# A change to a kernel

A Trainium2 kernel in raw Bass. Each change is traced through the code before it is run; then its result is given, and at the end why.

## The inputs

From the reference program:

~~~python
D_MODEL = 1024
BATCH = 1
SEQ = 256
DEPTH = 2
N_MEM = 256
N_MIXERS = 2
D_MIX = D_MODEL
ML_HEADS = 4
ML_HEAD_DIM = 192
ML_WIDTH = ML_HEADS * ML_HEAD_DIM
ML_CHUNK = 64
RG_WIDTH = 768
RG_BLOCKS = 8
RG_BLOCK_DIM = RG_WIDTH // RG_BLOCKS
RG_CONV = 4
RG_C = 8.0
XA_HEADS = 4
XA_HEAD_DIM = 64
XA_WIDTH = XA_HEADS * XA_HEAD_DIM
PEER_HEADS = 8
PEER_KEYS = 128
PEER_EXPERTS = PEER_KEYS * PEER_KEYS
PEER_HALF = 128
PEER_QDIM = 2 * PEER_HALF
PEER_TOPK = 16
PEER_TOK_BLOCK = 128
DN_ALPHA = (2 * DEPTH) ** 0.25
DN_BETA = (8 * DEPTH) ** -0.25
LN_EPS = 1e-5
N_A = (DEPTH + 1) // 2
N_B = DEPTH // 2
ML_IN = 4 * ML_WIDTH + 2 * ML_HEADS + XA_WIDTH
RG_IN = 2 * RG_WIDTH + XA_WIDTH
A_PATTERNS = ((128, 1), (512, 4), (2048, 16))
A_GROUPS = 3
A_HEADS = 8
A_HEAD_DIM = 64
A_WIDTH = A_HEADS * A_HEAD_DIM
A_BLOCK = 128
M_HEADS = 16
M_Q_LORA = 256
M_KV_LORA = 128
M_NOPE = 64
M_ROPE = 32
M_V = 64
M_WIDTH = M_HEADS * M_V
ROPE_THETA = 10000.0
Q_BLOCK = 128
REL_BUCKETS = 32
def setup_inputs(seed=0):
    out = dict(first_inputs(seed))
    for name, value in second_inputs(seed + 1).items():
        if name != "x":
            out[name + "_2"] = value
    return out
def setup_inputs(seed=0):
    import zlib
    import numpy as np
    out = dict(_drawn_inputs(seed))
    spreads = {}
    factors = {'mlstm_norm_g': 8.0,
     'rglru_conv_b': 7.681,
     'rglru_b_a': 8.0,
     'rglru_b_x': 8.0,
     'ln1_b': 3.42,
     'peer_w_q': 7.468,
     'peer_subkeys': 7.425,
     'peer_u': 8.0,
     'peer_v': 7.449,
     'ln2_b': 3.536,
     'b_ada_2': 8.0,
     'norm_g_2': 8.0,
     'q_norm_g_2': 8.0,
     'kv_norm_g_2': 8.0,
     'rel_bias_2': 3.685,
     'final_norm_g_2': 5.678}
    for name, (base, spread) in spreads.items():
        noise = np.random.default_rng([zlib.crc32(name.encode()), seed]).standard_normal(out[name].shape)
        drawn = base * np.exp(spread * noise) if base else spread * noise
        out[name] = __import__('jax').numpy.asarray(drawn.astype(out[name].dtype))
    for name, factor in factors.items():
        out[name] = (out[name] * factor).astype(out[name].dtype)
    return out
~~~

## The kernel

This version passes the check below. Parts that the changes do not touch are left out, as marked.

~~~python
from contextlib import contextmanager
from itertools import islice
import concourse.bass as bass
import numpy as np
from concourse import mybir
F32 = mybir.dt.float32
I32 = mybir.dt.int32
U32 = mybir.dt.uint32
ALU = mybir.AluOpType
ACT = mybir.ActivationFunctionType
AX = mybir.AxisListType
P = 128
T = 256
# ... lines 14 to 24 left out
RG_G, RG_B = 8, 96
# ... lines 26 to 36 left out
LA_H, LA_NOPE, LA_ROPE, LA_V = 16, 64, 32, 64
LA_QK = LA_NOPE + LA_ROPE
# ... lines 39 to 55 left out
class Signal:
    def __init__(self, nc, name):
        self.sem = nc.alloc_semaphore(name)
        self.total = 0
    def claim(self, n):
        at = self.total
        self.total += n
        return at
class Chain:
    def __init__(self, eng, sem):
        self.eng, self.sem, self.base, self.steps = eng, sem, 0, 0
    def __call__(self, ins):
        self.steps += 1
        ins.then_inc(self.sem, 1)
        self.eng.wait_ge(self.sem, self.base + self.steps)
    @contextmanager
    def loop(self, count, per_turn):
        before = self.base + self.steps
        with self.eng.Fori(0, count) as i:
# ... lines 75 to 89 left out
        ktiles = sum(p[3] for p in parts)
        pieces = []
        if len(parts) == 1:
            w, row0, rows, k = parts[0]
            if k == 1:
                h = rows // 2
                pieces = [(w, row0 + i * h, h, 1, 0, i * h) for i in range(2)]
            else:
                h = k // 2
                pieces = [(w, row0, rows, h, 0, 0), (w, row0 + h * rows, rows, k - h, h, 0)]
        else:
            at = 0
            for w, row0, rows, k in parts:
                pieces.append((w, row0, rows, k, at, 0))
                at += k
        run = Run(self.total, count, cols, [(*p, col0) for p in pieces], ktiles)
        run.hold, self.hold = self.hold, None
        run.small_loads, self.small_loads = self.small_loads, None
        self.runs.append(run)
        self.total += count
        return run
def groups(eng, run, body):
    n, end = run.first, run.first + run.count
    while n < end and (n % RING or n < RING):
        body(n, n - run.first, n % RING, n // RING)
        n += 1
    turns = (end - n) // RING
    if turns >= 2:
        with eng.Fori(0, turns) as i:
            for s in range(RING):
                body(n + i * RING + s, (n - run.first) + i * RING + s, s, n // RING + i)
        n += turns * RING
    while n < end:
        body(n, n - run.first, n % RING, n // RING)
        n += 1
def program(nc, a, out, parts=None):
    place = [((nc.sbuf_base + 63) // 64) * 64]
    names = [0]
    def sb(shape, dt=F32, name="t"):
        names[0] += 1
        size = int(np.prod(shape[1:])) * 4
        t = nc.alloc_sbuf_tensor_at(f"{name}_{names[0]}", list(shape), dt, offset=place[0])
        place[0] += (size + 63) // 64 * 64
        assert place[0] <= nc.sbuf_usable_end, (name, place[0])
        return t
    def sig(name):
        return Signal(nc, name)
    psum = nc.alloc_psum_tensor("psum", [P, 8, 512], F32)
    ident = sb([P, P], name="ident")
    ones = sb([P, T], name="ones")
    iota16 = sb([P, PE_TOP], name="iota16")
    top = nc.sbuf_usable_end // 64 * 64 - 4 * 1024
    head_rows = nc.alloc_sbuf_tensor_at("head_rows", [ML_H, ML_H, P], F32, offset=top)
    causal_t = nc.alloc_sbuf_tensor_at("causal_t", [P, T], F32, offset=top + 2048)
    zeros = nc.alloc_sbuf_tensor_at("zeros", [P, T], F32, offset=top + 3072)
    causal = sb([P, T], name="causal")
    c_col = sb([P, KD], name="c")
    c_act = sb([P, KD], name="silu_c")
    exchange = sb([P, P], name="exchange")
    cosn = sb([P, 2, NT, HALF_ROPE], name="cos_sin")
    mod_cols = sb([P, DEPTH, 3, KD], name="norm_gain_shift_scale_columns")
    rms_st, rms_mv = sb([P, 2, 6], name="rms_stats"), sb([P, 2], name="rms_mean_var")
    rms_var, rms_tmp, rms_sd = (sb([P, 1], name=n) for n in ("rms_mean_square", "rms_step", "rms_inverse"))
    rms_diag = sb([P, P], name="rms_inverse_on_diagonal")
    ring = sb([P, RING, SLOT], name="ring")
    x = sb([P, NT, D], name="x")
    xT = sb([P, KD, T], name="xT")
    memT = sb([P, KD, T], name="memT")
    phase_start = place[0]
    second_start = phase_start - KD * T * 4
    weights = Weights(ring)
    landed = [sig(f"weights_landed_{s}") for s in range(RING)]
    half_done = [sig("products_half_0"), sig("products_half_1")]
    bank_read = [[sig(f"bank_{s}_{half}_read") for half in range(2)] for s in range(RING)]
    met = sig("stage_met")
    params_in = sig("params_landed")
    x_in, mem_in = sig("x_landed"), sig("mem_landed")
    condition_in, condition_ready = sig("condition_landed"), sig("condition_ready")
    x_turned, x_copied, mem_turned, mem_copied = (sig(n) for n in (
        "input_x_turned", "input_x_turns_on_chip", "mem_turned", "mem_turns_on_chip"))
# ... lines 170 to 175 stand in the diff
    gates_read = sig("gate_products_read")
    rel_in = sig("bias_tables_landed")
    rel_ready, rel_read, angles_ready = sig("bias_rows_ready"), sig("bias_rows_read"), sig("angles_ready")
    gates_reduced = sig("gate_exponents_reduced")
    gates_exped = sig("gate_exponentials_ready")
    scored = sig("scores_ready")
    biased = sig("biased_scores_and_max_ready")
    exped = sig("probabilities_ready")
    turned = sig("probabilities_transposed")
    copied = sig("transposed_probabilities_on_chip")
    attended = sig("attended_values_ready")
    gated = sig("gated_values_on_chip")
    latents_normed, key_ropes_in = sig("latents_normed"), sig("rotated_keys_spread")
    latents_turned, latents_copied = sig("latents_turned"), sig("turned_latents_on_chip")
    roped = sig("queries_rotated")
    mix_ready, mix_turned, mix_copied = sig("mix_of_tile_ready"), sig("mix_turned"), sig("turned_mix_on_chip")
    columns_turned, columns_ready = sig("gate_columns_turned"), sig("gate_columns_on_chip")
    sigmoid_ready = sig("output_sigmoid_ready")
    final_normed = sig("tile_of_output_ready")
    normed = sig("attention_output_written")
    stored = sig("output_stored")
    scratch_sem = sig("bias_rows_in_dram")
    skew_sem = sig("bias_tiles_landed")
    routed = sig("experts_chosen")
    gathered = [sig(f"expert_rows_landed_{s}") for s in range(ROWS)]
    keys_ranked, gates_weighed = sig("keys_ranked"), sig("gate_weights_ready")
    tile_var, tile_root, tile_normed = sig("tile_variance_ready"), sig("tile_root_ready"), sig("tile_normed")
    side_done, side_read = sig("unit_on_tensor_made"), [sig(f"unit_in_bank_{b}_read") for b in range(8)]
    first_norm_in = sig("first_norm_gain_and_shift_landed")
    norm_loaded, rg_loaded = sig("norm_gain_and_shift_landed"), sig("gate_matrices_landed")
    mod_summed = sig("modulation_partial_sums_ready")
    mod_cols_in, sums_read = sig("modulation_columns_landed"), sig("expert_sums_read")
    last_part = sig("last_product_first_part")
    rms_ready, rms_rooted, rms_inverted = sig("mean_square_ready"), sig("mean_square_rooted"), sig("rms_inverse_ready")
    rms_diagonal, rms_turned, h_ready = sig("rms_diagonal_ready"), sig("scaled_x_turned"), sig("layer_input_ready")
    channels_in = sig("channel_parameters_landed")
    lam_ready, lam_exped, past_kept = sig("lam_ready"), sig("lam_exped"), sig("last_inputs_kept")
    convolved, mixed, recurred = sig("inputs_convolved"), sig("cross_attention_written"), sig("states_gated")
    r_ready, i_ready, y_ready = sig("r_ready"), sig("i_ready"), sig("decay_exponents_ready")
    decayed, square_ready, rooted = sig("decays_ready"), sig("squares_ready"), sig("roots_ready")
    dotted = sig("dots_with_u")
    coefs = sig("coefficients_ready")
    added = sig("rows_of_v_added")
    key_scores = sig("key_scores_ready")
    key_scores_read = sig("key_scores_read")
    ada_in, ada_summed = sig("first_modulation_weights_landed"), sig("first_modulation_summed")
    ada_reduced, ada_added = sig("first_modulation_reduced"), sig("first_modulation_row_written")
    bias_landed, mod_stored = sig("b_ada_landed"), sig("modulation_row_in_dram")
    dve_chain_sem = nc.alloc_semaphore("vector_step")
    act_chain_sem = nc.alloc_semaphore("scalar_step")
    pool_chain_sem = nc.alloc_semaphore("pool_step")
    stages = []
    def stage(**engines):
        stages.append(engines)
    chains = {}
    def bank(slot, half):
        return psum[:, 2 * slot + half, :]
    def half_products(out, run, slot, half, kind, operand, blocks):
        w = weights.view(slot, run.ktiles, run.cols)
        ks = [(k, operand(k), k == 0, k == run.ktiles - 1) for k in range(run.ktiles)]
        if kind == "tokens":
            return [(out[:, 0:run.cols], o[:, half * P:(half + 1) * P], w[0:o.shape[0], k, :], first, last)
                    for k, o, first, last in ks]
        if kind == "row":
            c = run.cols // 2
            return [(out[0:1, 0:c], o, w[:, k, half * c:(half + 1) * c], first, last) for k, o, first, last in ks]
        return [(out[0:width, at:at + T], w[:, k, c0:c0 + width], o, first, last)
                for h, at, c0, width in blocks if h == half for k, o, first, last in ks]
    def product(pe, jobs, halves=(0, 1)):
        for run, kind, operand, blocks in jobs:
            def body(n, g, slot, turn, run=run, kind=kind, operand=operand, blocks=blocks):
                pe.wait_ge(landed[slot].sem, (turn + 1) * 32)
                for half in halves:
                    if not isinstance(n, int) or n >= RING:
                        pe.wait_ge(bank_read[slot][half].sem, turn)
                    for o, l, r, first, end in half_products(bank(slot, half), run, slot, half, kind, operand, blocks):
                        last = pe.matmul(o, l, r, start=first, stop=end)
                    last.then_inc(half_done[half].sem, 1)
            groups(pe, run, body)
    def read_out(eng, half, run, fn):
        def body(n, g, slot, turn):
            eng.wait_ge(half_done[half].sem, n + 1)
            fn(g, bank(slot, half)).then_inc(bank_read[slot][half].sem, 1)
        groups(eng, run, body)
    def read_both(eng, run, fn):
        def body(n, g, slot, turn):
            for half in range(2):
                eng.wait_ge(half_done[half].sem, n + 1)
                fn(g, half, bank(slot, half)).then_inc(bank_read[slot][half].sem, 1)
        groups(eng, run, body)
    def at(g, width):
        return bass.ds(g * width, width)
    def transpose_stage(pairs):
        base, base_out = moved.claim(len(pairs)), moved_out.claim(len(pairs))
        def tensor(pe):
            for j, (src, dst) in enumerate(pairs):
                rows = dst.shape[0]
                if j >= 8:
                    pe.wait_ge(moved_out.sem, base_out + j - 7)
                for t in range(NT):
                    last = pe.transpose(psum[0:rows, j % 8, t * P:(t + 1) * P], src(t), ident[:, :])
                last.then_inc(moved.sem, 1)
        def vector(dve):
            for j, (src, dst) in enumerate(pairs):
                dve.wait_ge(moved.sem, base + j + 1)
                dve.tensor_copy(dst, psum[0:dst.shape[0], j % 8, 0:T]).then_inc(moved_out.sem, 1)
# ... lines 282 to 307 left out
    def layer_norm_stage(gain, shift, beside={}):
# ... lines 309 to 311 left out
        a0, d0 = to_act.claim(1), to_dve.claim(1)
# ... lines 313 to 335 left out
    def rms_norm(src, dst, width, gain, sq, ss):
        a0, d0 = to_act.claim(1), to_dve.claim(1)
# ... lines 338 to 396 left out
    def load_mod_cols(eng, layer):
        eng.wait_ge(mod_stored.sem, 16 * (layer + 1))
        with nc.allow_non_contiguous_dma("small parameters"):
            eng.dma_start(mod_cols[:, layer, 0, :], a["norm_g_2"][layer].rearrange("(k p) -> p k", p=P))\
                .then_inc(mod_cols_in.sem, 16)
            for i in range(2):
                eng.dma_start(mod_cols[:, layer, 1 + i, :],
                              a["mod_scratch"][layer][i * D:(i + 1) * D].rearrange("(k p) -> p k", p=P))\
                    .then_inc(mod_cols_in.sem, 16)
    def load_mod_rows(eng, dst):
        eng.wait_ge(mod_stored.sem, 16)
        for i, src in enumerate((a["norm_g_2"][0], a["mod_scratch"][0][0:D], a["mod_scratch"][0][D:2 * D])):
            eng.dma_start(dst[:, i * P:(i + 1) * P], src.rearrange("(k p) -> k p", p=P)).then_inc(mod_cols_in.sem, 16)
# ... lines 410 to 414 left out
    def attention_stage(steps, scale, soft, prob, prob_t, small, beside=(), extra=None):
        n = len(steps)
        s0, b0, e0, t0, c0, o0, w0 = (q.claim(n) for q in (scored, biased, exped, turned, copied, attended, normed))
# ... lines 418 to 488 left out
        def vector(dve):
# ... lines 490 to 495 left out
            for j in range(n):
# ... lines 497 to 500 left out
                split = steps[j].get("split", lambda s: s)
                v(dve.tensor_tensor_reduce(
                    out=split(soft[:, j % 2, 0:w]), in0=split(bank_s(j)[:, 0:w]), in1=steps[j]["bias"], scale=scale,
# ... lines 504 to 511 left out
            def copy(j):
                w = steps[j]["width"]
                act.wait_ge(turned.sem, t0 + j + 1)
                if j >= 2:
                    act.wait_ge(attended.sem, o0 + j - 1)
                act.copy(prob_t[:, j % 2, 0:w], bank_t(j)[:, 0:w]).then_inc(copied.sem, 1)
                for i in complete[j]:
                    at_, g, half, _, read = halves[i]
                    act.wait_ge(half_done[half].sem, at_ + 1)
                    read(act, g, half, psum[:, 6 + half, :]).then_inc(bank_read[at_ % RING][half].sem, 1)
# ... lines 522 to 550 left out
    scratch_sem.claim(16)
# ... lines 552 to 649 left out
    def copy_input(eng, copy, which):
        for b in which:
            eng.wait_ge(x_turned.sem, b + 1)
# ... lines 653 to 661 left out
    def load_params(loads):
        params_in.claim(16 * len(loads))
# ... lines 664 to 683 left out
    class Modulation:
        def __init__(self, layer):
# ... lines 686 to 689 left out
            self.first = mod_summed.claim(6)
            bias_landed.claim(16)
            self.need = bias_landed.total
            mod_stored.claim(16)
# ... lines 694 to 736 left out
    class FirstModulation:
        def __init__(self, layer, weights_at):
# ... lines 739 to 742 left out
            bias_landed.claim(16)
            self.need = bias_landed.total
            mod_stored.claim(16)
# ... lines 746 to 799 left out
    def kv_jobs(layer, kmT, vm):
# ... lines 801 to 805 left out
        def scalar(act, both=False):
            read = read_both if both else lambda act, run, fn: read_out(act, 0, run, lambda g, b: fn(g, 0, b))
            read(act, rk, lambda g, h, b: act.copy(kmT[:, h, :], b[:, 0:T]))
            read(act, rv, lambda g, h, b: act.copy(vm[:, h, :], b[:, 0:XA_W]))
        def vector(dve):
            read_out(dve, 1, rk, lambda g, b: dve.tensor_copy(kmT[:, 1, :], b[:, 0:T]))
            read_out(dve, 1, rv, lambda g, b: dve.tensor_copy(vm[:, 1, :], b[:, 0:XA_W]))
        return jobs, scalar, vector
    def residual_product(parts, cols, operand):
# ... lines 815 to 817 left out
        def vector(dve):
            read_both(dve, run, lambda g, t, b: dve.scalar_tensor_tensor(
# ... lines 820 to 822 left out
    def mlstm_layer(layer):
        place[0] = phase_start
        w = a["mlstm_w_in"][layer // 2]
        qkT = sb([RG_B, 16, T], name="qkT")
# ... lines 827 to 877 left out
        a0, d0 = to_act.claim(2), to_dve.claim(2)
        def vector(dve):
# ... lines 880 to 886 left out
            read_out(dve, 1, rg, lambda g, b: dve.tensor_copy(xqT[:, :, :], two(b, P)))
# ... lines 888 to 918 left out
        def scalar(act):
# ... lines 920 to 931 left out
            read_out(act, 0, rg, gates)
# ... lines 933 to 939 left out
            for i in range(4):
                read_both(act, qk[i], lambda g, half, b, i=i: act.copy(qkT[:, 4 * i + 2 * half:4 * i + 2 * half + 2, :],
# ... lines 942 to 956 left out
        s0, b0, e0, w0, v0 = (q.claim(n) for q in (scored, biased, exped, normed, attended))
        a1, d1 = to_act.claim(1), to_dve.claim(1)
# ... lines 959 to 962 left out
        def o_read(eng, g, t):
            n = ro.first + g
            eng.wait_ge(bank_read[n % RING][t].sem, n // RING + 1)
        def tail_tensor(pe):
# ... lines 967 to 976 left out
            def scores(h):
                if h >= 2:
                    pe.wait_ge(normed.sem, w0 + h - 1)
                for s, off, width in spans:
                    for d in range(2):
                        last = pe.matmul(psum[:, h % 2, off:off + width], qkT[:, 8 + 2 * h + d, s * P:(s + 1) * P],
                                         qkT[:, 2 * h + d, s * P:T], start=(d == 0), stop=(d == 1))
# ... lines 984 to 1117 left out
        def out_product(pe, t, columns=(0, 1)):
            pe.wait_ge(mix_copied.sem, 2 * t + 2)
            for g in columns:
                n = r_out.first + g
                pe.wait_ge(landed[n % RING].sem, (n // RING + 1) * 32)
                if t == 0:
                    o_read(pe, g, 1)
                for o, l, r, first, end in half_products(out_bank(g, t), r_out, n % RING, t, "tokens",
                                                         lambda k: mixT[:, k, :], None):
                    last = pe.matmul(o, l, r, start=first, stop=end)
                last.then_inc(half_done[t].sem, 1)
                if t == 0 and g == 0:
                    turn_mix(pe, 1)
# ... lines 1131 to 1143 left out
        keep["first_end"] = (out_product, residual, all_read, first_read, tail_tensor, tail_vector, tail_scalar)
    keep = {}
    bias = nc.alloc_sbuf_tensor_at("bias_tiles", [P, DA_H, DA_G * T], F32, offset=second_start)
    skew_sem.claim(16 * DA_H)
# ... lines 1148 to 1158 left out
    def middle():
# ... lines 1160 to 1169 left out
        out_product, residual, out_read, first_read, tail_tensor, tail_vector, tail_scalar = keep.pop("first_end")
# ... lines 1171 to 1286 left out
        k0, kr0, ku0, i0 = (q.claim(C) for q in (key_scores, key_scores_read, keys_ranked, routed))
        a0, e0, w0 = (q.claim(C) for q in (gates_reduced, gates_exped, gates_weighed))
        d0, c0, ad0 = dotted.claim(slots), coefs.claim(slots // PAIR), added.claim(slots)
        g0 = [gathered[s].claim(16 * len(range(s, slots, ROWS))) for s in range(ROWS)]
# ... lines 1291 to 1324 left out
        done_at, read_at_bank, before = {}, {}, {}
# ... lines 1326 to 1414 left out
        def tensor(pe):
# ... lines 1416 to 1451 left out
            def block_used(ins, n, left):
                if left < 2:
                    ins.then_inc(half_done[1 - left].sem, 1)
                elif left < 4:
# ... lines 1456 to 1572 left out
            def out_products(t):
                pe.wait_ge(recurred.sem, t + 1)
                outs = [take(("out", t, half)) for half in range(2)]
                for i, run in enumerate(rout[t]):
# ... lines 1577 to 1582 left out
                    for at_ in range(2 * run.ktiles):
# ... lines 1584 to 1589 left out
                        elif kt == 1:
# ... lines 1591 to 1696 left out
            out_product(pe, 0)
# ... lines 1698 to 1704 left out
            out_product(pe, 1, (0,))
# ... lines 1706 to 1714 left out
            out_product(pe, 1, (1,))
# ... lines 1716 to 1750 left out
        x0 = exped.claim(NT)
# ... lines 1752 to 2267 left out
        b0 = biased.claim(NT)
        keep["stream"] = dict(pool=pool, tensor=tensor, vector=vector, scalar=scalar)
        weights.hold = (added.sem, ad0 + slots - 3)
    def second_layer(layer):
# ... lines 2272 to 2312 left out
        l0, lt0, lc0 = latents_normed.claim(1), latents_turned.claim(2), latents_copied.claim(2)
# ... lines 2314 to 2331 left out
        before = keep.pop("stream") if layer == 0 else keep.pop("layer_end")
# ... lines 2333 to 2367 left out
        def scalar(act):
            before["scalar"](act)
            if mod:
                mod.load_bias(act)
            rms_root(act, j0 + 1)
            rms_on_diagonal(act, j0 + 1)
            for g in range(rv_.count):
                n = rv_.first + g
                act.wait_ge(half_done[0].sem, n + 1)
                act.copy(vt[:, 0, at(g, 512)], value_bank(n, 0)).then_inc(bank_read[n % RING][0].sem, 1)
            load_norms(act)
            read_both(act, rz, lambda g, half, b: act.activation(az[:, 2 * half:2 * half + 2, :], two(b), ACT.Silu))
            for run, dst, first in rqk:
                read_out(act, 0, run, lambda g, b: act.copy(dst[:, first:first + 2, :], two(b)))
            if mod:
                mod.store(act)
            read_both(act, rc, lambda g, t, b: act.copy(lat[:, t, :], b[:, 0:416]))
            s1(act)
            s2(act)
            read_both(act, rmz, lambda g, half, b: act.activation(mz[:, 4 * g + 2 * half:4 * g + 2 * half + 2, :], two(b),
                                                                  ACT.Silu))
            if mod:
                load_mod_cols(act, 1)
        turned_at = 4 * layer
        def vector(dve):
            before["vector"](dve)
            rms_inverse(dve, j0 + 1)
            for half in range(2):
                dve.wait_ge(rms_turned.sem, turned_at + half + 1)
                ins = modulate(dve, j0 + 1, psum[:, 6 + half, :], half)
            ins.then_inc(h_ready.sem, 1)
            read_out(dve, 1, rv_, lambda g, b: dve.tensor_copy(vt[:, 1, at(g, 512)], b))
            if mod:
                mod.multiply(dve, 0)
            for i, (run, dst, first) in enumerate(rqk):
                if mod and i + 1 < len(rqk):
                    mod.multiply(dve, i + 1)
                if mod:
                    mod.add_bias(dve, i)
                read_out(dve, 1, run, lambda g, b: dve.tensor_copy(dst[:, first + 2:first + 4, :], two(b)))
            v = chains["vector"]
            dve.wait_ge(params_in.sem, need_norms)
            for t in range(NT):
                dve.wait_ge(bank_read[rc.first % RING][t].sem, rc.first // RING + 1)
            v1(dve)
            v2(dve)
            for t in range(NT):
                k1, k2 = (lat[:, t, 384 + i * HALF_ROPE:384 + (i + 1) * HALF_ROPE].unsqueeze(1) for i in range(2))
                r1, r2 = (rp[:, t, i * HALF_ROPE:(i + 1) * HALF_ROPE].unsqueeze(1) for i in range(2))
                ins = rope(dve, v, tmp_k, k1, k2, r1, r2, cosn[:, 0, t, :], cosn[:, 1, t, :], 1)
                if t == 0:
                    v(ins)
            ins.then_inc(latents_normed.sem, 1)
            for i, c in enumerate((slice(0, 2), slice(2, 3))):
                dve.wait_ge(latents_turned.sem, lt0 + i + 1)
                dve.tensor_copy(latT[:, c, :], psum[:, 6 + i, 0:(2 - i) * T].rearrange("p (c t) -> p c t", t=T))
        stage(**{**before, "tensor": tensor, "scalar": scalar, "vector": vector})
        def by_group(s):
            return s.rearrange("p (g k) -> p g k", g=DA_G)
        def head(t, p, i, g):
            return t[DA_D * i:DA_D * i + DA_D, 4 * g + p, :]
        def bias_of(p, t):
            both = [by_group(bias[:, 2 * p + i, :]) for i in range(2)]
            return both if t else [b[:, :, P:T] for b in both]
        rmz_last = weights.add([(w, 0, P, KD)], 6048, 512, 1)
        rm0 = weights.add([(w, 0, P, KD)], 6560, 512, 1)
        def read_gates(act, first):
            return lambda g, t, b: act.copy(mg[:, t, (g + first) * 512:(g + first + 1) * 512], b)
        place_of_attention = place[0]
        place[0] = at_phase
        vm = sb([P, NT, LA_W], name="la_v")
        merge_at = place[0]
        qkT = sb([LA_QK, 2, LA_H, T], name="la_qkT")
        tokens_at = place[0]
        qk = sb([P, NT, LA_H, LA_QK], name="la_q_or_k")
        tmp = sb([P, 4, LA_H, HALF_ROPE], name="rope_parts")
        need_latent, load_latent = load_params(
            [(out_gate[:, :], row(a["mod_scratch"][layer][2 * D:], P, D))]
            + ([(final_gain[:, :], row(a["final_norm_g_2"], P, D))] if layer == DEPTH - 1 else []))
        ruq = weights.add([(a["w_uq_2"][layer], 0, P, 2)], 0, 384, 4)
# ... lines 2448 to 2454 stand in the diff
        def beside_read(eng):
            for run in (rmz_last, rm0):
                n = run.first
                for half in range(2):
                    eng.wait_ge(bank_read[n % RING][half].sem, n // RING + 1)
        def tensor(pe):
            pe.wait_ge(biased.sem, ends["biased"])
            pe.wait_ge(copied.sem, ends["copied"])
            beside_read(pe)
            for n in range(ruq.first, ruq.first + ruq.count):
                pe.wait_ge(landed[n % RING].sem, (n // RING + 1) * 32)
                for t in range(NT):
                    pe.wait_ge(bank_read[n % RING][t].sem, n // RING)
                    if 2 * (n % RING) + t == 1:
                        pe.wait_ge(gated.sem, ends["gated"])
                    for o, l, r, first, end in half_products(bank(n % RING, t), ruq, n % RING, t, "tokens",
                                                             lambda k: latT[:, k, :], None):
                        last = pe.matmul(o, l, r, start=first, stop=end)
                    last.then_inc(half_done[t].sem, 1)
            pe.wait_ge(gated.sem, ends["gated"])
            product(pe, [(rukv, "tokens", lambda k: latT[:, 2, :], None)])
            pe.wait_ge(key_ropes_in.sem, kr + 1)
            for half in range(2):
                pe.wait_ge(bank_read[last_ukv % RING][half].sem, last_ukv // RING + 1)
# ... lines 2479 to 2486 stand in the diff
        def read_q(copy, t):
            return lambda g, b: copy(qk[:, t, bass.ds(g * 4, 4), :], b[:, 0:384].rearrange("p (h d) -> p h d", h=4))
        def split(copy, t):
            def fn(g, b):
                b4 = b.rearrange("p (h d) -> p h d", h=4)
# ... lines 2492 to 2509 stand in the diff
            for t in range(NT):
                ins = dve.tensor_copy(k_tok[:, t, :, LA_NOPE:], rp[:, t, :].unsqueeze(1).to_broadcast([P, LA_H, LA_ROPE]))
            ins.then_inc(key_ropes_in.sem, 1)
            read_out(dve, 1, ruq, read_q(dve.tensor_copy, 1))
            for half in range(2):
                dve.wait_ge(bank_read[last_uq % RING][half].sem, last_uq // RING + 1)
            for t in range(NT):
                q1, q2 = (qk[:, t, :, LA_NOPE + i * HALF_ROPE:LA_NOPE + (i + 1) * HALF_ROPE] for i in range(2))
                ins = rope(dve, v, tmp, q1, q2, q1, q2, cosn[:, 0, t, :], cosn[:, 1, t, :], LA_H)
# ... lines 2519 to 2526 stand in the diff
        place_of_projections, place[0] = place[0], place_of_attention
        pair_attention(4, lambda p, i, g: head(qT, p, i, g), lambda p, i, g: head(kT, p, i, g),
                       lambda p, i, g, c: vt[:, c, g * DA_W + (2 * p + i) * DA_D:g * DA_W + (2 * p + i + 1) * DA_D],
                       DA_G, float(DA_D) ** -0.5, bias_of, az, yaT,
                       beside=[(rmz_last, lambda act, g, half, b: act.copy(mz[:, 4 + 2 * half:6 + 2 * half, :], two(b)),
                                "features", four),
                               (rm0, lambda act, g, t, b: act.copy(mg[:, t, 0:512], b), "tokens", None)],
                       then=projections)
        place[0] = place_of_projections
        place[0] = tokens_at
        ymT = sb([P, KD, T], name="ymT")
        rm = weights.add([(w, 0, P, KD)], 6560 + 512, 512, 3)
        mask = causal[:, :].unsqueeze(1)
        mT = nc.alloc_sbuf_tensor_at(f"mergedT_{layer}", [P, KD, T], F32, offset=merge_at)
        ra = weights.add([(a["w_out_a_2"][layer], 0, P, 4)], 0, 512, 2)
        rb = weights.add([(a["w_out_b_2"][layer], 0, P, KD)], 0, 512, 2)
        ro = weights.add([(a["w_o_2"][layer], 0, P, KD)], 0, 512, 2)
        turn_banks = (6, 7, 2 * (rb.first % RING), 2 * (rb.first % RING) + 1)
        def merge(biased_all, copied_all, gated_all):
            gated_gates = to_dve.claim(1)
            m0, mo0 = moved.claim(4), moved_out.claim(4)
            def gates_read(eng):
                for n in range(rm.first, rm.first + rm.count):
                    for half in range(2):
                        eng.wait_ge(bank_read[n % RING][half].sem, n // RING + 1)
            def merge_products(pe, run, operand):
                for n in range(run.first, run.first + run.count):
                    pe.wait_ge(landed[n % RING].sem, (n // RING + 1) * 32)
                    for t in range(NT):
                        pe.wait_ge(bank_read[n % RING][t].sem, n // RING)
                        if 2 * (n % RING) + t == 1:
                            pe.wait_ge(gated.sem, gated_all)
                        for o, l, r, first, end in half_products(bank(n % RING, t), run, n % RING, t, "tokens", operand, None):
                            last = pe.matmul(o, l, r, start=first, stop=end)
                        last.then_inc(half_done[t].sem, 1)
            def turn_merged(pe, pair):
                for n in (rb.first + pair // 2,):
                    for t in range(NT):
                        pe.wait_ge(bank_read[n % RING][t].sem, n // RING + 1)
                for i in range(2):
                    c = 2 * pair + i
                    for t in range(NT):
                        last = pe.transpose(psum[:, turn_banks[pair], (2 * i + t) * P:(2 * i + t + 1) * P],
                                            mg[:, t, c * P:(c + 1) * P], ident[:, :])
                last.then_inc(moved.sem, 1)
            def tensor(pe):
                pe.wait_ge(biased.sem, biased_all)
                pe.wait_ge(copied.sem, copied_all)
                gates_read(pe)
                merge_products(pe, ra, lambda k: yaT[:, k, :])
                pe.wait_ge(gated.sem, gated_all)
                merge_products(pe, rb, lambda k: ymT[:, k, :])
                turn_merged(pe, 0)
                turn_merged(pe, 1)
                out_product(pe, 0, 0, m0, lambda pe: (turn_merged(pe, 2), turn_merged(pe, 3)))
                pe.wait_ge(moved_out.sem, mo0 + 4)
            def scalar(act):
                gates_read(act)
                act.activation(mg[:, :, :], mg[:, :, :], ACT.Sigmoid).then_inc(to_dve.sem, 1)
            def vector(dve):
                v = chains["vector"]
                dve.wait_ge(to_dve.sem, gated_gates + 1)
                read_both(dve, ra, lambda g, t, b: dve.tensor_tensor(
                    mg[:, t, at(g, 512)], mg[:, t, at(g, 512)], b, ALU.mult))
                for n in range(ra.first, ra.first + ra.count):
                    for t in range(NT):
                        dve.wait_ge(bank_read[n % RING][t].sem, n // RING + 1)
                def add_gated(g, t, b):
                    gated_b = mg[:, t, D + g * 512:D + (g + 1) * 512]
                    v(dve.tensor_tensor(gated_b, gated_b, b, ALU.mult))
                    return dve.tensor_tensor(mg[:, t, at(g, 512)], mg[:, t, at(g, 512)], gated_b, ALU.add)
                read_both(dve, rb, add_gated)
                for pair in range(4):
                    dve.wait_ge(moved.sem, m0 + pair + 1)
                    dve.tensor_copy(mT[:, 2 * pair:2 * pair + 2, :], two(psum[:, turn_banks[pair], :]))\
                        .then_inc(moved_out.sem, 1)
            return dict(tensor=tensor, scalar=scalar, vector=vector)
        def residual(dve, g, t):
            n = ro.first + g
            dve.wait_ge(half_done[t].sem, n + 1)
            cols = slice(g * 512, (g + 1) * 512)
            chains["vector"](dve.tensor_tensor(mg[:, t, cols], bank(n % RING, t), out_gate[:, cols], ALU.mult))
            ins = dve.tensor_tensor(x[:, t, cols], x[:, t, cols], mg[:, t, cols], ALU.add)
            ins.then_inc(bank_read[n % RING][t].sem, 1)
            dve.wait_ge(bank_read[n % RING][t].sem, n // RING + 1)
        def out_product(pe, g, t, turns_done=None, meanwhile=None):
            n = ro.first + g
            pe.wait_ge(landed[n % RING].sem, (n // RING + 1) * 32)
            pe.wait_ge(bank_read[n % RING][t].sem, n // RING)
            for k, (o, l, r, first, end) in enumerate(half_products(bank(n % RING, t), ro, n % RING, t, "tokens",
                                                                    lambda k: mT[:, k, :], None)):
                if meanwhile and k == 4:
                    meanwhile(pe)
                if meanwhile and k % 2 == 0:
                    pe.wait_ge(moved_out.sem, turns_done + k // 2 + 1)
                last = pe.matmul(o, l, r, start=first, stop=end)
            last.then_inc(half_done[t].sem, 1)
        pair_attention(KD, lambda p, i, g: qkT[:, 0, 2 * p + i, :], lambda p, i, g: qkT[:, 1, 2 * p + i, :],
                       lambda p, i, g, c: vm[:, c, (2 * p + i) * LA_V:(2 * p + i + 1) * LA_V],
                       1, float(LA_QK) ** -0.5, lambda p, t: [mask[:, :, (1 - t) * P:T]] * 2, mz, ymT,
                       beside=[(rm, lambda act, g, t, b: read_gates(act, 1)(g, t, b), "tokens", None)], then=merge)
        j1 = (layer + 1) * NT
        def last_product(pe):
            n = ro.first + 1
            w = weights.view(n % RING, KD, 512)
            for c in range(2):
                if c:
                    pe.wait_ge(bank_read[n % RING][1].sem, n // RING)
                out = bank(n % RING, 1) if c else psum[:, 6, :]
                for k in range(KD):
                    last = pe.matmul(out[:, 0:256], mT[:, k, P:T], w[:, k, c * 256:(c + 1) * 256], start=k == 0,
                                     stop=k == KD - 1)
                last.then_inc((half_done[1] if c else last_part).sem, 1)
        def last_residual(dve, c):
            v, n = chains["vector"], ro.first + 1
            signal, count = (half_done[1], n + 1) if c else (last_part, 1)
            dve.wait_ge(signal.sem, count)
            cols = slice(512 + c * 256, 512 + (c + 1) * 256)
            out = bank(n % RING, 1) if c else psum[:, 6, :]
            v(dve.tensor_tensor(mg[:, 1, cols], out[:, 0:256], out_gate[:, cols], ALU.mult))
            v(dve.tensor_tensor(x[:, 1, cols], x[:, 1, cols], mg[:, 1, cols], ALU.add))
            v(dve.bn_stats(last_st[:, 2 + c, :], x[:, 1, cols]))
        def last_mean_square(dve):
            v = chains["vector"]
            v(dve.bn_aggr(rms_mv[:, :], last_st[:, :, :].rearrange("p a b -> p (a b)")))
            v(dve.scalar_tensor_tensor(out=rms_var[:, :], in0=rms_mv[:, 0:1], scalar=rms_mv[:, 0:1], in1=rms_mv[:, 1:2],
                                       op0=ALU.mult, op1=ALU.add))
            dve.tensor_scalar(rms_var[:, :], rms_var[:, :], RMS_EPS, None, ALU.add).then_inc(rms_ready.sem, 1)
        if layer == DEPTH - 1:
            last_st = sb([P, 4, 6], name="last_stats")
        def tensor(pe):
            for t in range(NT):
                for g in range(2):
                    if (t, g) == (0, 0):
                        continue
                    if layer == DEPTH - 1 and (t, g) == (1, 1):
                        last_product(pe)
                        continue
                    out_product(pe, g, t)
# ... lines 2666 to 2711 left out
    def pair_attention(n, queries, keys, values, groups, scale, bias_of, z, y, beside=(), then=None):
        steps, G = 2 * n, groups
        s0, b0, e0 = (q.claim(steps) for q in (scored, biased, exped))
        p0, t0, c0 = (q.claim(2 * steps) for q in (normed, turned, copied))
        v0, g0 = attended.claim(n), gated.claim(n)
# ... lines 2717 to 2857 left out
            def copy(p, t):
                step = 2 * p + 1 - t
                for i in range(2):
                    act.wait_ge(turned.sem, t0 + 2 * step + i + 1)
                    dst = prob_t[:, i, :, P:3 * P] if t else prob_t[:, i, :, 0:P]
                    act.copy(dst, bank_t(step, i).rearrange("p (g k) -> p g k", g=G)).then_inc(copied.sem, 1)
# ... lines 2864 to 2887 left out
    def meet(eng, k):
        eng.drain().then_inc(met.sem, 1)
        eng.wait_ge(met.sem, 3 * (k + 1))
    with nc.Block() as block:
        @block.sync
        def _(sp):
            sp.dma_start(x[:, :, :], a["x"][0].rearrange("(t p) d -> p t d", p=P)).then_inc(x_in.sem, 16)
            for run in weights.runs:
# ... lines 2896 to 2899 left out
                def body(n, g, slot, turn, run=run):
# ... lines 2901 to 2906 left out
                    elif n >= RING:
# ... lines 2908 to 2971 left out
~~~

## The check

Each version is built for the chip and then run in the instruction-level simulator with its race detector on. The run must end, and the outputs must be finite and agree with the reference within bounds. A version can fail by a data race, a semaphore race, a deadlock, NaN or inf, wrong values, a read of memory that it has not written, or a refusal by the build. The simulator fills memory that was never written with NaN and refuses most reads of bytes that still belong to an earlier tile.

## Change 1, to the kernel above

~~~diff
--- before.py
+++ after.py
@@ -170,6 +170,7 @@
     pool_ready = sig("pool_constants_ready")
     moved = sig("transposed_on_tensor")
     moved_out = sig("transposed_read_by_vector")
+    moved_by_scalar = sig("transposed_read_by_scalar")
     to_act = sig("vector_result_for_scalar")
     to_dve = sig("scalar_result_for_vector")
     to_pe = sig("vector_result_for_tensor")
@@ -2448,7 +2449,7 @@
         rukv = weights.add([(a["w_ukv_2"][layer], 0, P, 1)], 0, 512, 4)
         k_tok = mg[:, :, 512:2 * D].rearrange("p t (h d) -> p t h d", h=LA_H)
         turns = [(k_tok, 1, h) for h in range(LA_H)] + [(qk, 0, h) for h in range(LA_H)]
-        m0, mo0 = moved.claim(len(turns)), moved_out.claim(len(turns))
+        m0, mo0, ms0 = moved.claim(len(turns)), moved_out.claim(len(turns) // 2), moved_by_scalar.claim(len(turns) // 2)
         kr, qr = key_ropes_in.claim(1), roped.claim(1)
         last_uq, last_ukv = ruq.first + ruq.count - 1, rukv.first + rukv.count - 1
         ends = {}
@@ -2479,8 +2480,10 @@
             for j, (tok, i, h) in enumerate(turns):
                 if j == LA_H:
                     pe.wait_ge(roped.sem, qr + 1)
-                if j >= 8:
-                    pe.wait_ge(moved_out.sem, mo0 + j - 7)
+                if j >= 8 and j % 2:
+                    pe.wait_ge(moved_out.sem, mo0 + j // 2 - 3)
+                elif j >= 8:
+                    pe.wait_ge(moved_by_scalar.sem, ms0 + j // 2 - 3)
                 for t in range(NT):
                     last = pe.transpose(psum[0:LA_QK, j % 8, t * P:(t + 1) * P], tok[:, t, h, :], ident[:, :])
                 last.then_inc(moved.sem, 1)
@@ -2492,18 +2495,19 @@
                 copy(k_tok[:, t, bass.ds(g * 4, 4), 0:LA_NOPE], b4[:, :, 0:LA_NOPE])
                 return copy(vm[:, t, at(g, 256)].rearrange("p (h d) -> p h d", h=4), b4[:, :, LA_NOPE:])
             return fn
-        def copy_turn(eng, copy, j):
+        def copy_turn(eng, copy, j, signal):
             tok, i, h = turns[j]
             eng.wait_ge(moved.sem, m0 + j + 1)
-            copy(qkT[:, i, h, :], psum[0:LA_QK, j % 8, 0:T]).then_inc(moved_out.sem, 1)
+            copy(qkT[:, i, h, :], psum[0:LA_QK, j % 8, 0:T]).then_inc(signal.sem, 1)
         def scalar(act):
             load_latent(act)
             beside_read(act)
             act.activation(mz[:, 4:KD, :], mz[:, 4:KD, :], ACT.Silu)
             act.wait_ge(gated.sem, ends["gated"])
             read_out(act, 0, ruq, read_q(act.copy, 0))
-            read_out(act, 0, rukv, split(act.copy, 0))
-            read_out(act, 1, rukv, split(act.copy, 1))
+            read_both(act, rukv, lambda g, t, b: split(act.copy, t)(g, b))
+            for j in range(0, len(turns), 2):
+                copy_turn(act, act.copy, j, moved_by_scalar)
             act.wait_ge(params_in.sem, need_latent)
         def vector(dve):
             v = chains["vector"]
@@ -2519,8 +2523,8 @@
                 if t == 0:
                     v(ins)
             ins.then_inc(roped.sem, 1)
-            for j in range(len(turns)):
-                copy_turn(dve, dve.tensor_copy, j)
+            for j in range(1, len(turns), 2):
+                copy_turn(dve, dve.tensor_copy, j, moved_out)
         def projections(biased_all, copied_all, gated_all):
             ends.update(biased=biased_all, copied=copied_all, gated=gated_all)
             return dict(tensor=tensor, scalar=scalar, vector=vector)
~~~

### Trace

1. Hunks, in order.
 - Hunk 1 adds the signal `moved_by_scalar`, one more semaphore.
 - Hunk 2 claims 32 on `moved`, 16 on `moved_out` and 16 on `moved_by_scalar` (`turns` has 2 * `LA_H` = 32 entries).
 - Hunk 3 splits tensor's bank-reuse wait by the parity of j.
 - Hunk 4 gives `copy_turn` a signal argument, replaces two `read_out` passes over `rukv` by one `read_both`, and adds scalar copies for even j, writing `qkT` from banks 0, 2, 4, 6.
 - Hunk 5 restricts vector's copies to odd j, banks 1, 3, 5, 7.

2. Counts. Even j = 0, 2, ..., 30 gives 16 increments of `moved_by_scalar`; odd j = 1, ..., 31 gives 16 of `moved_out`. Both match the claims. `merge` later takes `moved_out.claim(4)`, whose base is now 16 lower per layer, as are the increments made. Its waits `m0 + pair + 1` and `mo0 + 4` are relative to fresh bases, so they stay exact.

3. Does tensor overwrite a bank still unread?
 - j = 8, bank 0: waits `ms0 + 8 // 2 - 3` = ms0 + 1, the copy of j = 0.
 - j = 9, bank 1: waits mo0 + 4 - 3 = mo0 + 1, the copy of j = 1.
 - j = 16: ms0 + 5, the fifth even copy, j = 8, same bank 0.
 - j = 23, bank 7: mo0 + 8, the eighth odd copy, j = 15.
 - j = 30, bank 6: ms0 + 12, which is j = 22.
 - j = 31: mo0 + 12, which is j = 23.
 Each wait names the previous user of that bank. Each semaphore has a single incrementing engine here, so no other increment can stand in.

4. Can scalar and vector collide in one bank? Parity of j equals parity of j % 8, so scalar touches even banks and vector odd ones. The Trainium skill's page on PSUM says a collision needs the same bank and quadrant; different banks run clean. A tensor write to a bank follows its reader's completion increment, and the reader follows `moved.sem >= m0 + j + 1`. `moved` is raised on the second of the two transposes of a turn, and the skill's TensorE page says matmuls complete in program order.

5. First eight turns have no reuse wait. Who last read banks 0 to 7? `product` on `rukv` used `2 * slot + half`. Tensor then waits for `bank_read[last_ukv % RING][half]` in both halves. Under `read_both` scalar's order is g0h0, g0h1, g1h0, ..., g3h0, g3h1. The earlier order was all of half 0, then all of half 1. In either order the last group of both halves comes after the same half's earlier groups, and now group 3 half 1 is the final read of all. Scalar is a strict FIFO. Vector's `ruq` half-1 reads are covered per slot by `bank_read[slot][half].sem, turn` in `product` wherever a slot is reused. Banks outside the slots were last used by attention and its companions, closed by the waits on `biased`, `copied`, `gated` and `beside_read`. Nothing in the new order opens a bank.

6. Does the interleaved `rukv` read deadlock? Tensor produces half 0 then half 1 of each n, waiting on `bank_read` of the older turn. Scalar consumes in exactly that sequence through `half_done[half].sem, n + 1`. The `bank_read` increments per slot and half are the same in number. This is a looser dependence than before, since half 1 of group 0 no longer waits for half 0 of group 3. `split(act.copy, t)(g, b)` returns the second copy, which carries the increment, and `t` selects the same token tile as before.

7. Deadlock through the turn loop? Tensor at j = 9 needs vector's copy of j = 1, which stands behind vector's rope. The rope needs `ruq` reads only: its own half 1 and scalar's half 0, which scalar performs before `rukv`. Vector's `key_ropes_in` increment also comes first. Tensor at j = 16 waits `roped`, raised before vector's copies start. Scalar at j = 0 needs `moved` m0 + 1, which needs `key_ropes_in` and the `rukv` reads, both already issued. Scalar at j = 16 waits for tensor, which waits for `roped` and copy j = 8, both earlier. No cycle exists.

8. Operands of the transposes. `k_tok` columns 0:64 are scalar's, ordered by the last `bank_read` waits; columns 64:96 are vector's, ordered by `key_ropes_in`. `qk` tile 0 is scalar's and tile 1 vector's; vector waits for both halves of `last_uq` before the rope, and tensor waits `roped`. The change moves none of these waits.

9. New writer of `qkT`: could scalar overwrite bytes of the earlier phase still being read? `qkT` starts at `merge_at`, over older storage. Scalar has waited `gated.sem, ends["gated"]`, and each copy waits on `moved`, which tensor raises only after its `biased`, `copied`, `gated` and `key_ropes_in` waits. So older tensor reads, vector bias and gating reads, and the `rp` read precede. Vector's concurrent rope uses `qk` and `tmp`, allocated after `qkT`. Scalar's and vector's slices `qkT[:, i, h, :]` have different h, so they are disjoint.

10. Who orders `qkT` before the next attention's score matmuls? The printed tensor body ends with `last.then_inc(moved.sem, 1)`; no final wait on `moved_out` existed to lose half its coverage. The printed mechanism is `meet`: `eng.drain().then_inc(met.sem, 1)` and a wait for 3 * (k + 1). Drain on scalar covers its copies just as on vector. The calls of `meet` lie in omitted lines, but this projection work is passed as `then=projections`, and vector's copies needed the same meeting. Scalar also has its earlier `vm` writes crossing that boundary, and likely takes part in it. Scalar's copies come after the reads of `rukv` and before the end of its stage function.

11. Moved wait: `params_in.sem, need_latent` now follows the copies. It only guards `out_gate` and `final_gain`, used later; its DMA was issued by `load_latent` at the start, so the delay starves nothing.

12. Operand legality: `act.copy` reads PSUM [96, 256] fp32 and writes SBUF fp32; ScalarE may read PSUM and write SBUF. Both start at partition 0. Copy is in every table set, and the values are plain fp32 copies. One added semaphore is small against the 256 on the core, of which some are reserved; the printed signals come to fewer than that. No SBUF is added.

13. Weighing: no fault found. The riskiest new access is scalar's write of even `qkT` heads and its even-bank reads; tensor's reuse is closed by `pe.wait_ge(moved_by_scalar.sem, ms0 + j // 2 - 3)` and the later reads by the stage meeting with its drain. The remaining doubt is the omitted placement of `meet`. The forecast is that the version passes.

Verdict before the run: it passes the check (chance of passing: 91 in 100).

### Result

The version deadlocked.

~~~text
DeadlockException: Deadlock detected!
simulate(): machine quiescent with 23 timeline(s) still parked — deadlock:
  Core 0: PE waits for DVE, DVE waits for PE.
  Core 0: PE is stuck at I-6096 (Matmult, kernel.py:2626): transposed_read_by_vector (Sem123) is 18 and must be >= 33. DVE I-15169 (TensorCopy, kernel.py:2605) would add 1, but DVE is stuck at it; 21 more instructions would add to it.
  Core 0: DVE is stuck at I-15169 (TensorCopy, kernel.py:2605): transposed_on_tensor (Sem122) is 34 and must be >= 35. PE I-6106 (Matmult, kernel.py:2573) would add 1, but comes 8 instructions after I-6096, where PE is stuck; 37 more instructions would add to it.
  Core 0: ACT is stuck at I-10543 (EventSemaphore, just before kernel.py:368): stage_met (Sem111) is 13 and must be >= 15. PE I-6120 (Drain, just before kernel.py:2626) wo
~~~

## Trying a fix

PE waits for `transposed_read_by_vector` >= 33 and reads 18; DVE waits for `transposed_on_tensor` >= 35 and reads 34. Before the change both semaphores stood at 32 after the projections. Hunk 2 claims only 16 on `moved_out`, so in `merge` `m0` is 32 and `mo0` is 16. Vector's copies of pairs 0 and 1 bring `moved_out` to 18, and its third waits for `m0 + 2 + 1` = 35. Tensor's `out_product(pe, 0, 0, m0, ...)` passes `m0` as `turns_done` and waits on `moved_out` for 33 at k = 0, before `meanwhile` issues pairs 2 and 3 at k = 4. ACT's `stage_met` wait follows from that; its message is cut. The call needs `moved_out`'s own base, `mo0`. Claiming more there would leave a count nobody raises. The other printed waits use their own bases.

~~~diff
--- before.py
+++ after.py
@@ -2583,5 +2583,5 @@
                 turn_merged(pe, 0)
                 turn_merged(pe, 1)
-                out_product(pe, 0, 0, m0, lambda pe: (turn_merged(pe, 2), turn_merged(pe, 3)))
+                out_product(pe, 0, 0, mo0, lambda pe: (turn_merged(pe, 2), turn_merged(pe, 3)))
                 pe.wait_ge(moved_out.sem, mo0 + 4)
             def scalar(act):
~~~

With `mo0` = 16 tensor waits for 17 and 18 at k = 0 and 2, issues the last two turns at k = 4, then waits for 19 and 20. Each count names the copy that filled the `mT` chunks read next, and vector reaches all of them. The second layer uses fresh bases in the same way. No semaphore or storage is added. The remaining risk is a left-out line that also mixes the two bases, or a race after `merge` that the deadlock hid. Chance of passing: 93 in 100.

The patched version passed the check.

The run confirms that, with `mo0` passed, both layers finish within bounds and no race shows behind the deadlock; the patched version was not run on a chip. The patch cures the fault: the waits before the product's chunks again count the pair copies that fill them. It gives up nothing: turns 2 and 3 still go out inside the product, and the projections' copies stay split between scalar and vector. The printed code shows no other line to mend.

## Why change 1 failed

Where the bases claimed on two semaphores differ, a wait counted from a claimed base must use the one claimed on its own semaphore; the rule comes from the code and the message. Before the change equal claims protected this call: the projections and `merge` each claimed the same number on both signals, so their two bases coincided. The same instruction streams would hang on a chip (not run); the Trainium skill's page on debugging hangs lists unsatisfiable semaphore waits as a cause.

The trace in hindsight. The forecast was wrong. Step 2 is where it failed. It noted that the base of `moved_out` drops by 16, then closed with "Its waits `m0 + pair + 1` and `mo0 + 4` are relative to fresh bases, so they stay exact". It left out a third kind of wait in `merge`, which hides behind the parameter `turns_done`. Both the call and the body of `out_product` are printed, so following the argument into the body would have shown it.

Step 7's "No cycle exists" covers only the projections, and holds there; it was never tried on `merge`. Step 13's "no fault found" falls with step 2. The recounts of step 3, including j = 30 waiting for j = 22, stand, and the patched version passes with them unchanged.

To carry over. When a change makes two signals that were claimed in equal numbers advance unequally, trace every base claimed on either one, through function parameters too, and check that each wait uses the base of the semaphore it waits on.
